# A change to a kernel

A Trainium2 kernel in Tile for eight cores. Each change is traced through the code before it is run; then its result is given, and at the end why.

## The reference

~~~python
import math
import jax, jax.numpy as jnp
from jax import lax
import numpy as np
D_MODEL = 1024
BATCH = 1
SEQ = 2048
DEPTH = 1
N_HEADS = 16
HEAD_DIM = D_MODEL // N_HEADS
N_MIXERS = 2
CHUNK = 64
LEFT_CHUNKS = 8
BAND = (LEFT_CHUNKS + 1) * CHUNK
REL_CLIP = 128
N_REL = (CHUNK - 1) + REL_CLIP + 1
Q_BLOCK = 128
D_FF = int(math.ceil(D_MODEL * 8 / 3 / 256) * 256)
N_A_LAYERS = (DEPTH + N_MIXERS - 1) // N_MIXERS
RMS_EPS = 1e-6
kernel_name = "hybrid_chunkattn_stickbreak_trunk"
def rms_norm(x, g):
    xf = x.astype(jnp.float32)
    y = xf * lax.rsqrt(jnp.mean(xf * xf, axis=-1, keepdims=True) + RMS_EPS)
    return (y * g.astype(jnp.float32)).astype(x.dtype)
def split_heads(h, w_qkv):
    b, s, _ = h.shape
    qkv = (h @ w_qkv).reshape(b, s, 3, N_HEADS, HEAD_DIM)
    qkv = jnp.transpose(qkv, (2, 0, 3, 1, 4))
    return qkv[0], qkv[1], qkv[2]
def merge_heads(o):
    b, h, s, d = o.shape
    return jnp.transpose(o, (0, 2, 1, 3)).reshape(b, s, h * d)
def chunk_relpos_attention(h, w_qkv, w_o, rel_bias):
    b, s, _ = h.shape
    n_chunks = s // CHUNK
    q, k, v = split_heads(h, w_qkv)
    i_idx = np.arange(CHUNK)[:, None]
    j_idx = np.arange(BAND)[None, :]
    rel = np.clip(LEFT_CHUNKS * CHUNK + i_idx - j_idx, -(CHUNK - 1), REL_CLIP) + (CHUNK - 1)
    bias = jnp.take(rel_bias, jnp.asarray(rel, dtype=jnp.int32), axis=1).astype(jnp.float32)
    scale = 1.0 / math.sqrt(HEAD_DIM)
    outs = []
    for c in range(n_chunks):
        k0 = max(0, (c - LEFT_CHUNKS) * CHUNK)
        k1 = (c + 1) * CHUNK
        n_keys = k1 - k0
        q_blk = q[:, :, c * CHUNK:(c + 1) * CHUNK]
        sc = jnp.einsum('bhqd,bhkd->bhqk', q_blk, k[:, :, k0:k1]).astype(jnp.float32) * scale
        sc = sc + bias[None, :, :, BAND - n_keys:]
        p = jax.nn.softmax(sc, axis=-1).astype(v.dtype)
        outs.append(jnp.einsum('bhqk,bhkd->bhqd', p, v[:, :, k0:k1]))
    o = jnp.concatenate(outs, axis=2)
    return merge_heads(o) @ w_o
def stick_breaking_attention(h, w_qkv, w_o):
    b, s, _ = h.shape
    q, k, v = split_heads(h, w_qkv)
    scale = 1.0 / math.sqrt(HEAD_DIM)
    outs = []
    for qb in range(s // Q_BLOCK):
        n_keys = (qb + 1) * Q_BLOCK
        q_blk = q[:, :, qb * Q_BLOCK:(qb + 1) * Q_BLOCK]
        z = jnp.einsum('bhqd,bhkd->bhqk', q_blk, k[:, :, :n_keys]).astype(jnp.float32) * scale
        t_pos = qb * Q_BLOCK + np.arange(Q_BLOCK)
        causal = jnp.asarray((np.arange(n_keys)[None, :] < t_pos[:, None])[None, None])
        log_keep = jnp.where(causal, jax.nn.log_sigmoid(-z), 0.0)
        suffix = lax.cumsum(log_keep, axis=3, reverse=True) - log_keep
        a = jnp.where(causal, jnp.exp(jax.nn.log_sigmoid(z) + suffix), 0.0).astype(v.dtype)
        outs.append(jnp.einsum('bhqk,bhkd->bhqd', a, v[:, :, :n_keys]))
    o = jnp.concatenate(outs, axis=2)
    return merge_heads(o) @ w_o
def swiglu(h, w_gate, w_up, w_down):
    return (jax.nn.silu(h @ w_gate) * (h @ w_up)) @ w_down
def setup_float32(seed: int = 0) -> dict:
    key = jax.random.key(0)
    ks = jax.random.split(key, 12)
    d, f = D_MODEL, D_FF
    nrm = lambda k, shape, fan: jax.random.normal(k, shape, jnp.float32) * (fan ** -0.5)
    gain = lambda k: 1.0 + 0.02 * jax.random.normal(k, (DEPTH, d), jnp.float32)
    return {
        "x": jax.random.normal(ks[0], (BATCH, SEQ, d), jnp.float32),
        "g_pre_mix": gain(ks[1]),
        "g_post_mix": gain(ks[2]),
        "w_qkv": nrm(ks[3], (DEPTH, d, 3 * d), d),
        "w_o": nrm(ks[4], (DEPTH, d, d), d),
        "rel_bias": 0.5 * jax.random.normal(ks[5], (N_A_LAYERS, N_HEADS, N_REL), jnp.float32),
        "g_pre_ffn": gain(ks[6]),
        "g_post_ffn": gain(ks[7]),
        "w_gate": nrm(ks[8], (DEPTH, d, f), d),
        "w_up": nrm(ks[9], (DEPTH, d, f), d),
        "w_down": nrm(ks[10], (DEPTH, f, d), f),
    }
def reference_float32(x, g_pre_mix, g_post_mix, w_qkv, w_o, rel_bias, g_pre_ffn, g_post_ffn, w_gate, w_up, w_down):
    for i in range(DEPTH):
        h = rms_norm(x, g_pre_mix[i])
        if i % N_MIXERS == 0:
            m = chunk_relpos_attention(h, w_qkv[i], w_o[i], rel_bias[i // N_MIXERS])
        else:
            m = stick_breaking_attention(h, w_qkv[i], w_o[i])
        x = x + rms_norm(m, g_post_mix[i])
        h = rms_norm(x, g_pre_ffn[i])
        x = x + rms_norm(swiglu(h, w_gate[i], w_up[i], w_down[i]), g_post_ffn[i])
    return x
_drawn_inputs = setup_float32
def setup_float32(seed=0):
    import zlib
    import numpy as np
    out = dict(_drawn_inputs(seed))
    spreads = {}
    factors = {'g_post_mix': 3.414, 'g_pre_ffn': 3.305, 'g_post_ffn': 4.957}
    for name, (base, spread) in spreads.items():
        noise = np.random.default_rng([zlib.crc32(name.encode()), seed]).standard_normal(out[name].shape)
        drawn = base * np.exp(spread * noise) if base else spread * noise
        out[name] = __import__('jax').numpy.asarray(drawn.astype(out[name].dtype))
    for name, factor in factors.items():
        out[name] = (out[name] * factor).astype(out[name].dtype)
    return out
def setup_inputs():
    return {k: jnp.asarray(v).astype(jnp.bfloat16) for k, v in setup_float32(0).items()}
def reference(**inputs):
    out = reference_float32(**{k: v.astype(jnp.float32) for k, v in inputs.items()})
    return jax.tree.map(lambda v: v.astype(jnp.bfloat16), out)
~~~

## The kernel

This version passes the check below.

~~~python
import numpy as np
import concourse.bass as bass
import concourse.tile as tile
from concourse import mybir
from concourse.libnrt import (
    PhysicalAddress,
    get_dma_mask_from_physical,
    logical_to_physical_core_id,
)
BF = mybir.dt.bfloat16
F32 = mybir.dt.float32
ACT = mybir.ActivationFunctionType
ALU = mybir.AluOpType
EPS = 1e-6
H = 16
FF = 2816
NF = 22
FORCE = 0
def input_shard_spec():
    return {"x": (None, ("core_a", "core_b", "hbm"), None)}
def _peer(arm, r):
    lg = arm.logical - arm.logical % 8 + r
    me = logical_to_physical_core_id(arm.logical, arm.node_id_4, trn_type="TRN2")
    phys = logical_to_physical_core_id(lg, arm.node_id_4, trn_type="TRN2")
    pa = PhysicalAddress.from_phys(phys)
    return dict(
        pid=pa.pnc,
        routing_id=pa.rid,
        dma_engine_mask=get_dma_mask_from_physical(me, phys),
    )
def _inc(arm, src):
    lg = arm.logical - arm.logical % 8 + src
    me = logical_to_physical_core_id(arm.logical, arm.node_id_4, trn_type="TRN2")
    phys = logical_to_physical_core_id(lg, arm.node_id_4, trn_type="TRN2")
    return bin(get_dma_mask_from_physical(phys, me)).count("1")
def kernel(tc, ins, outs):
    nc = tc.nc
    out = outs[0]
    x_d, wqkv_d, wo_d = ins["x"], ins["w_qkv"], ins["w_o"]
    GROUPS = [list(range(8))]
    POOL, SP = mybir.EngineType.Pool, mybir.EngineType.SP
    from contextlib import ExitStack
    es = ExitStack()
    with es:
        sb = es.enter_context(tc.sbuf_pool(name="sb", bufs=1))
        dr = es.enter_context(
            tc.tile_pool(name="dr", bufs=1, space=bass.MemoryType.DRAM)
        )
        ps = es.enter_context(tc.psum_pool(name="ps", bufs=1))
        def T(name, shape, dtype, offset):
            return sb.tile(shape, dtype, name=name, offset=offset)
        WK, WV, WQ, WO, GA, UP, REST = 0, 16384, 32768, 49152, 65536, 110592, 155648
        cur = [REST]
        def R(name, shape, dtype):
            n = int(np.prod(shape[1:])) * (2 if dtype == BF else 4)
            o = cur[0]
            cur[0] += (n + 31) // 32 * 32
            t = T(name, shape, dtype, o)
            return t
        wk = T("wk", [128, 8, 1024], BF, WK)
        wv = T("wv", [128, 8, 1024], BF, WV)
        wq = T("wq", [128, 8, 1024], BF, WQ)
        wo = T("wo", [128, 8, 1024], BF, WO)
        x_sb = R("x_sb", [128, 2, 1024], BF)
        act0_off = cur[0]
        cur[0] += 5632
        hT = T("hT", [128, 8, 256], BF, act0_off)
        x2 = [x_sb[:, i, :] for i in range(2)]
        gpm = R("gpm", [128, 1024], BF)
        qbd_off = cur[0]
        qbd = R("qbd", [128, 2, 8, 2, 128], BF)
        kt_own = R("kt_own", [128, 8, 256], BF)
        kt_halo = R("kt_halo", [128, 2, 8, 256], BF)
        v_own = R("v_own", [128, 2, H, 65], BF)
        v_halo = R("v_halo", [128, 2, 2, H, 65], BF)
        eb_off = cur[0]
        eb = R("eb", [128, H, 2, 128], BF)
        ident = R("ident", [128, 128], BF)
        anti = R("anti", [128, 128], BF)
        gT = R("gT", [128, 16], F32)
        stat = R("stat", [128, 72], F32)
        mhalf = R("mhalf", [128, 1], F32)
        cnt = R("cnt", [128, 6], F32)
        flag = R("flag", [1, 1], mybir.dt.int32)
        b191 = R("b191", [128, H], BF)
        pass
        def after(inst, *others):
            for o in others:
                tc.add_manual_dep(
                    inst.ins, o.ins.name,
                    mybir.DependencyInfo(mybir.DependencyClass.Sync, mybir.DependencyReason.DATA),
                    reason="bound the loads in flight",
                )
        stream = []
        def load(dst, src, ahead=2, behind=None):
            d = nc.sync.dma_start(out=dst, in_=src)
            if behind is None and len(stream) >= ahead:
                behind = stream[-ahead]
            if behind is not None:
                after(d, behind)
            stream.append(d)
            return d
        rb = T("rb", [H, 192], BF, GA)
        ext = T("ext", [H, 384], BF, GA + 512)
        nb = T("nb", [H, 1], F32, GA + 2048)
        graw = T("graw", [16, 128], BF, GA + 4096)
        x_v = x_d[0].rearrange("(t p) c -> p t c", p=128)
        wqkv_v = wqkv_d[0].rearrange("(k p) c -> p k c", p=128)
        nc.sync.dma_start(out=x_sb[:, 0, :], in_=x_v[:, 0, :])
        nc.scalar.dma_start(out=x_sb[:, 1, :], in_=x_v[:, 1, :])
        nc.sync.dma_start(
            out=graw[0:8, :], in_=ins["g_pre_mix"][0].rearrange("(a b) -> a b", b=128)
        )
        nc.scalar.dma_start(
            out=graw[8:16, :], in_=ins["g_pre_ffn"][0].rearrange("(a b) -> a b", b=128)
        )
        for k0 in range(0, 8, 2):
            load(wk[:, k0 : k0 + 2, :], wqkv_v[:, k0 : k0 + 2, 1024:2048], 99)
        nc.gpsimd.dma_start(out=rb[:], in_=ins["rel_bias"][0])
        warm = T("warm", [128, 128], BF, UP + 4096)
        nc.vector.memset(warm[:], 0.0)
        nc.vector.memset(mhalf[:], -0.5)
        nc.vector.memset(kt_halo[:], 0.0)
        nc.vector.memset(v_halo[:, 0], 0.0)
        nc.gpsimd.memset(ext[:], 1.0)
        wps = ps.tile([128, 128], F32, name="wps", tag="acc", bufs=2)
        for _ in range(23):
            nc.tensor.matmul(wps[:], lhsT=warm[:], rhs=warm[:], start=True, stop=True)
        nc.gpsimd.memset(anti[:], 0.0)
        nc.gpsimd.affine_select(
            out=anti[:], in_=anti[:], compare_op=ALU.not_equal, fill=1.0, base=-127,
            pattern=[[1, 128]], channel_multiplier=1,
        )
        nc.gpsimd.memset(ident[:], 0.0)
        nc.gpsimd.affine_select(
            out=ident[:], in_=ident[:], compare_op=ALU.not_equal, fill=1.0, base=0,
            pattern=[[-1, 128]], channel_multiplier=1,
        )
        nc.gpsimd.memset(v_halo[:, 1], 0.0)
        nstat = [0]
        rstd_last = []
        def st_col():
            c = nstat[0]
            nstat[0] += 1
            return stat[:, c : c + 1]
        def rstd_of(last, first=None):
            r, e = st_col(), st_col()
            if first is None:
                nc.gpsimd.tensor_scalar(e, last, EPS, None, ALU.add)
            else:
                f = st_col()
                nc.gpsimd.tensor_scalar(f, first, EPS, None, ALU.add)
                nc.gpsimd.tensor_tensor(e, last, f, ALU.add)
            rstd_last[:] = [nc.gpsimd.tensor_tensor(r, e, mhalf[:], ALU.pow)]
            return r
        sq = [T(f"sq{t}", [128, 1024], BF, UP + 2048 * t) for t in range(2)]
        dg = [T(f"dg{t}", [128, 128], F32, UP + 4608 + 512 * t) for t in range(2)]
        ones = T("ones", [128, 128], F32, UP + 5632)
        nc.vector.memset(ones[:], 1.0)
        ms = [st_col(), st_col()]
        nc.scalar.activation(sq[0][:], x_sb[:, 0, :], ACT.Square, scale=1.0 / 32, accum_out=ms[0])
        tps = {}
        for t in range(2):
            for k0 in (0, 4):
                tps[t, k0] = tp = ps.tile(
                    [128, 4, 128], F32, name="tp", tag="st", bufs=4
                )
                for k in range(4):
                    nc.tensor.matmul(
                        tp[:, k, :], lhsT=x_sb[:, t, (k0 + k) * 128 : (k0 + k + 1) * 128],
                        rhs=anti[:], start=True, stop=True,
                    )
            if t == 0:
                gps = ps.tile([128, 512], F32, name="gps", tag="o", bufs=2)
                nc.tensor.matmul(gps[:, 0:16], lhsT=graw[:], rhs=ident[0:16, 0:16], start=True, stop=True)
                nc.vector.tensor_copy(gT[:], gps[:, 0:16])
        for t in range(2):
            dve_h = nc.vector.tensor_tensor(
                hT[:, 0:4, t * 128 : (t + 1) * 128], tps[t, 0][:],
                gT[:, 0:4].unsqueeze(2).to_broadcast([128, 4, 128]), ALU.mult,
            )
        for t in range(2):
            for k in range(4):
                act_h = nc.scalar.activation(
                    hT[:, 4 + k, t * 128 : (t + 1) * 128], tps[t, 4][:, k], ACT.Copy,
                    scale=gT[:, 4 + k : 5 + k],
                )
        sq_1 = nc.vector.scalar_tensor_tensor(
            sq[1][:], x_sb[:, 1, :], 1.0 / 1024, x_sb[:, 1, :], ALU.mult, ALU.mult, accum_out=ms[1]
        )
        after(sq_1, dve_h)
        rs = [rstd_of(m) for m in ms]
        after(nc.vector.tensor_scalar(nb[:], rb[:, 191:192], -1.0, None, ALU.mult), sq_1)
        after(nc.scalar.activation(ext[:, 64:256], rb[:], ACT.Exp, bias=nb[:], scale=1.0), act_h)
        nc.gpsimd.tensor_copy(ext[:, 0:64], ext[:, 64:65].to_broadcast([H, 64]))
        ext_d = dr.tile([H, 384], BF, name="ext_d")
        nc.gpsimd.dma_start(out=ext_d[:], in_=ext[:])
        nc.gpsimd.memset(cnt[:], 0.0)
        gap = T("gap", [H, 192], F32, GA + 8192)
        junk = T("junk", [H, 192], F32, GA + 9216)
        def count(v, lo, hi, c):
            o = junk if v.shape[0] == H else junkl
            nc.vector.scalar_tensor_tensor(o[:], v, lo, v, ALU.max, ALU.is_equal, accum_out=cnt[0 : v.shape[0], c : c + 1])
            nc.vector.scalar_tensor_tensor(o[:], v, hi, v, ALU.min, ALU.is_equal, accum_out=cnt[0 : v.shape[0], c + 1 : c + 2])
        one = st_col()
        nc.gpsimd.memset(one, 1.0)
        for k0 in range(0, 8, 2):
            load(wv[:, k0 : k0 + 2, :], wqkv_v[:, k0 : k0 + 2, 2048:3072], 3)
        load(wq[:, :, 0:512], wqkv_v[:, :, 0:512], 3)
        load(wq[:, :, 512:1024], wqkv_v[:, :, 512:1024], 1)
        exd = ext_d[:]
        for h0 in (0, 8):
            load(
                eb[:, h0 : h0 + 8],
                bass.AP(exd.tensor, exd.offset + 384 * h0, [[1, 128], [384, 8], [1, 256]]),
                99,
            )
        nc.gpsimd.memset(v_own[:, :, :, 64:65], 1.0)
        kacc = [
            ps.tile([128, 2, 256], F32, name="kacc", tag="acc" if j < 2 else "st", bufs=2 if j < 2 else 4) for j in range(4)
        ]
        for k0 in range(0, 8, 2):
            for dt in range(8):
                for k in range(k0, k0 + 2):
                    nc.tensor.matmul(
                        kacc[dt // 2][:, dt % 2, :], lhsT=wk[:, k, dt * 128 : (dt + 1) * 128],
                        rhs=hT[:, k, :], start=(k == 0 and dt % 2 == 0), stop=(k == 7), skip_group_check=True,
                    )
        rps = ps.tile([128, 512], F32, name="rps", tag="o", bufs=2)
        rcol = R("rcol", [128, 2], F32)
        rbc = R("rbc", [128, 256], F32)
        for t in range(2):
            after(nc.vector.tensor_scalar(dg[t][:], anti[:], rs[t], None, ALU.mult), sq_1)
            nc.tensor.matmul(rps[:, t * 128 : (t + 1) * 128], lhsT=ones[:], rhs=dg[t][:], start=True, stop=True)
            nc.tensor.matmul(rps[:, 256 + t : 257 + t], lhsT=dg[t][:], rhs=ones[:, 0:1], start=True, stop=True)
        nc.vector.tensor_copy(rbc[:], rps[:, 0:256])
        nc.vector.tensor_copy(rcol[:], rps[:, 256:258])
        for j in range(4):
            kt_last = nc.vector.tensor_tensor(
                kt_own[:, 2 * j : 2 * j + 2, :], kacc[j][:], rbc[:].unsqueeze(1).to_broadcast([128, 2, 256]), ALU.mult
            )
        vacc = {}
        for i, (t, n) in enumerate(((0, 0), (0, 1), (1, 0), (1, 1))):
            vacc[t, n] = ps.tile([128, 512], F32, name="va", tag="st" if i < 2 else "acc", bufs=4 if i < 2 else 2)
        for k0 in range(0, 8, 2):
            for t, n in ((0, 0), (0, 1), (1, 0), (1, 1)):
                for k in range(k0, k0 + 2):
                    nc.tensor.matmul(
                        vacc[t, n][:], lhsT=hT[:, k, t * 128 : (t + 1) * 128],
                        rhs=wv[:, k, n * 512 : (n + 1) * 512], start=(k == 0), stop=(k == 7),
                    )
        for t, n in ((0, 0), (0, 1), (1, 0), (1, 1)):
            nc.scalar.activation(
                v_own[:, t, n * 8 : (n + 1) * 8, 0:64], vacc[t, n][:].rearrange("p (h d) -> p h d", d=64),
                ACT.Copy, scale=rcol[:, t : t + 1],
            )
        after(nc.vector.tensor_scalar(gap[:], rb[:], nb[:], None, ALU.add), kt_last)
        count(gap[:], -40.0, 40.0, 4)
        wg = T("wg", [128, 8, FF], BF, GA)
        wu = T("wu", [128, 8, FF], BF, UP)
        pieces = []
        for a in (0, 4):
            pieces.append((kt_own[:, a : a + 4, :], kt_halo, lambda d, a=a: kt_halo[:, d, a : a + 4, :]))
        for t in range(2):
            pieces.append((v_own[:, t], v_halo, lambda d, t=t: v_halo[:, d, t]))
        with tc.collective(
            replica_groups=GROUPS, shared_outs=[kt_halo[:], v_halo[:]], sems=4, alternate_barrier_sems=True
        ) as cc:
            for arm in tc.SwitchCoreId([POOL], n=256):
                rank = arm.logical % 8
                if rank == 7:
                    cc.wait_entry_barrier(synchronizes=[kt_halo[:], v_halo[:]])
                for i, (own, _, slot) in enumerate(pieces):
                    for d in (1, 2):
                        if rank + d < 8:
                            cc.remote_dma(
                                slot(2 - d), own, remote_sem=cc.sems[i], **_peer(arm, rank + d),
                            )
                for i, (_, _, slot) in enumerate(pieces):
                    inc = sum(_inc(arm, rank - d) for d in (1, 2) if rank - d >= 0)
                    if inc:
                        cc.wait_inc(
                            cc.sems[i], inc, acquire=[slot(0), slot(1)], expected_ns=(5000, 5000, 7000, 7000)[i]
                        )
        PB = [
            T(f"P{j}", [128, 2, 5, 2, 128], BF, WV + 5120 * j if j < 3 else WK + 5120 * (j - 3)) for j in range(5)
        ]
        On = T("On", [128, 1024], BF, WK + 10240)
        OT = T("OT", [128, 8, 128], BF, WK + 12288)
        mg = T("mg", [128, 1024], BF, WK + 14336)
        linv = [R(f"linv{i}", [128, H], F32) for i in range(2)]
        th = [R(f"th{j}", [128, 2, 128], F32) for j in range(2)]
        junkl = R("junkl", [128, H], BF)
        assert cur[0] <= 212863 and nstat[0] <= 72, cur[0]
        def q_proj(m):
            qa = ps.tile([128, 512], F32, name="qa", tag="acc", bufs=2)
            for k in range(8):
                nc.tensor.matmul(
                    qa[:, 0:256], lhsT=wq[:, k, m * 128 : (m + 1) * 128], rhs=hT[:, k, :],
                    start=(k == 0), stop=(k == 7),
                )
            qv = qa[:, 0:256].rearrange("p (t q) -> p t q", q=128)[:, :, ::-1]
            rv = rbc[:].rearrange("p (t q) -> p t q", q=128)[:, :, ::-1]
            last = nc.vector.scalar_tensor_tensor(qbd[:, :, m, 0, :], qv, 0.125, rv, ALU.mult, ALU.mult)
            return last
        def kt_tile(i, m):
            if i < 4:
                return kt_halo[:, i // 2, m, (i % 2) * 128 : (i % 2 + 1) * 128]
            return kt_own[:, m, (i - 4) * 128 : (i - 3) * 128]
        def v_tile(i, h):
            if i < 4:
                return v_halo[:, i // 2, i % 2, h, :]
            return v_own[:, i - 4, h, :]
        npb = [0]
        pbuf = {}
        def scores(qt, m):
            pair = PB[npb[0] // 2 % 5]
            npb[0] += 1
            P = pbuf[qt, m] = pair[:, m % 2]
            half = [slice(0, 64), slice(64, 128)]
            s = [ps.tile([128, 4, 128], F32, name="s", tag="st", bufs=4) for a in range(2)]
            for t in (3, 2, 1, 0):
                for a in range(2):
                    nc.tensor.matmul(
                        s[a][:, t], lhsT=kt_tile(qt + t + 1, m)[half[a]], rhs=qbd[half[a], qt, m, 0],
                        start=True, stop=True,
                    )
            for a in range(2):
                nc.scalar.activation(P[:, 1:5, a], s[a][:], ACT.Exp)
            ebv = eb[:, 2 * m : 2 * m + 2, ::-1, :].rearrange("p h t q -> p t h q")
            nc.vector.tensor_tensor(P[:, 3:5], P[:, 3:5], ebv, ALU.mult)
            if m % 2 == 0:
                return
            s = [ps.tile([128, 2, 128], F32, name="s", tag="st", bufs=4) for a in range(2)]
            for i in range(2):
                for a in range(2):
                    nc.tensor.matmul(
                        s[a][:, i], lhsT=kt_tile(qt, m - 1 + i)[half[a]], rhs=qbd[half[a], qt, m - 1 + i, 0],
                        start=True, stop=True,
                    )
            for a in range(2):
                nc.scalar.activation(pair[:, :, 0, a], s[a][:], ACT.Exp)
            nc.gpsimd.memset(pair[64:128, :, 0, :, 64:128], 0.0)
        ops = {}
        def pv(qt, m):
            P = pbuf[qt, m]
            if m % 2 == 0:
                ops[qt] = ps.tile([128, 4, 65], F32, name="o", tag="o", bufs=2)
            o = ops[qt]
            for a in range(2):
                for i, t in enumerate((3, 4, 1, 2, 0)):
                    nc.tensor.matmul(
                        o[:, 2 * (m % 2) + a, :], lhsT=P[:, t, a, :], rhs=v_tile(qt + t, 2 * m + a),
                        start=(i == 0), stop=(i == 4),
                    )
            if m % 2:
                g = m // 2
                lv = linv[qt][:, 4 * g : 4 * g + 4]
                nc.vector.reciprocal(lv, o[:, :, 64:65].rearrange("p h o -> p (h o)"))
                nc.vector.tensor_tensor(
                    On[:, g * 256 : (g + 1) * 256].rearrange("p (h d) -> p h d", d=64),
                    o[:, :, 0:64], lv.unsqueeze(2).to_broadcast([128, 4, 64]), ALU.mult,
                )
        def out_steps(qt, On, OT, mg):
            for half in range(2):
                tp = ps.tile([128, 4, 128], BF, name="tpo", tag="acc", bufs=2)
                for k in range(4):
                    nc.tensor.transpose(tp[:, k, :], On[:, (4 * half + k) * 128 : (4 * half + k + 1) * 128], ident[:])
                nc.vector.tensor_copy(OT[:, 4 * half : 4 * half + 4], tp[:])
                yield
            parts = []
            for n in range(2):
                ma = ps.tile([128, 512], F32, name="ma", tag="acc", bufs=2)
                for k in range(8):
                    nc.tensor.matmul(
                        ma[:], lhsT=OT[:, k, :], rhs=wo[:, k, n * 512 : (n + 1) * 512],
                        start=(k == 0), stop=(k == 7),
                    )
                c = st_col()
                sl = slice(n * 512, (n + 1) * 512)
                nc.scalar.activation(h2[:, sl], ma[:], ACT.Square, scale=1.0 / 32, accum_out=c)
                nc.vector.tensor_tensor(mg[:, sl], ma[:], gpm[:, sl], ALU.mult)
                parts.append(c)
                if n == 0:
                    yield
            r = rstd_of(parts[1], parts[0])
            nc.vector.scalar_tensor_tensor(x2[qt], mg, r, x_sb[:, qt, :], ALU.mult, ALU.add)
            c = st_col()
            nc.scalar.activation(h2[:], x2[qt], ACT.Square, scale=1.0 / 32, accum_out=c)
            r2 = rstd_of(c)
            nc.vector.tensor_scalar(h2[:], x2[qt], r2, None, ALU.mult)
        def out_proj(*args):
            for _ in out_steps(*args):
                pass
        def ffn_in(qt):
            for half in range(2):
                tp2 = ps.tile([128, 4, 128], BF, name="tp2", tag="acc", bufs=2)
                for k in range(4):
                    nc.tensor.transpose(tp2[:, k, :], h2[:, (4 * half + k) * 128 : (4 * half + k + 1) * 128], ident[:])
                nc.vector.tensor_tensor(
                    h2T[qt][:, 4 * half : 4 * half + 4], tp2[:],
                    gT[:, 8 + 4 * half : 12 + 4 * half].unsqueeze(2).to_broadcast([128, 4, 128]), ALU.mult,
                )
        nth = [0]
        def ffn_up(rt, j):
            tag = "acc" if (rt, j) < (0, 3) else "st"
            a = ps.tile([128, 2, 2, 128], F32, name="gu", tag=tag, bufs=2 if tag == "acc" else 4)
            for gi, w in enumerate((wg, wu)):
                for c in range(2):
                    f = 2 * j + c
                    for k in range(8):
                        nc.tensor.matmul(
                            a[:, gi, c, :], lhsT=w[:, k, f * 128 : (f + 1) * 128], rhs=h2T[rt][:, k, :],
                            start=(k == 0), stop=(k == 7),
                        )
            t = th[nth[0] % 2]
            nth[0] += 1
            nc.scalar.activation(t[:], a[:, 0], ACT.Tanh, scale=0.5)
            nc.vector.scalar_tensor_tensor(t[:], t[:], 1.0, a[:, 0], ALU.add, ALU.mult)
            nc.vector.scalar_tensor_tensor(
                act[rt][:, 2 * j : 2 * j + 2, :], t[:], 0.5, a[:, 1], ALU.mult, ALU.mult
            )
        def with_true_max():
            for t in range(2):
                nc.sync.dma_start(out=x_sb[:, t, :], in_=x_v[:, t, :])
            a0 = act[0][:].rearrange("p a b -> p (a b)")
            a1 = act[1][:].rearrange("p a b -> p (a b)")
            fon = [a0[:, 0:1024], a0[:, 1024:2048]]
            P = a0[:, 2048:2688]
            PT = a1[:, 2048:2688].rearrange("p (t q) -> p t q", q=128)
            tab = a1[:, 0:2048].rearrange("p (h t k) -> p h t k", h=8, t=2)
            frb, fext = a0[0:H, 2048:2240], a0[0:H, 2240:2624]
            rbd = ins["rel_bias"][0]
            nc.sync.dma_start(out=frb, in_=rbd)
            nc.sync.dma_start(
                out=b191[:], in_=bass.AP(rbd.tensor, rbd.offset + 191, [[0, 128], [192, H]]),
                allow_slow_non_contiguous=True,
            )
            nc.vector.tensor_copy(fext[:, 64:256], frb)
            nc.vector.tensor_copy(fext[:, 0:64], frb[:, 0:1].to_broadcast([H, 64]))
            nc.vector.tensor_copy(fext[:, 256:384], frb[:, 191:192].to_broadcast([H, 128]))
            fext_d = dr.tile([H, 384], BF, name="fext_d")
            nc.sync.dma_start(out=fext_d[:], in_=fext)
            fd = fext_d[:]
            far = stat[:, nstat[0] : nstat[0] + H]
            nstat[0] += H
            nc.vector.tensor_copy(far, b191[:])
            absent = []
            for slot in range(2):
                c = st_col()
                nc.vector.tensor_scalar(c, v_halo[:, slot, 0, 0, 64:65], -1.0, 3e38, ALU.add, ALU.mult)
                absent.append(c)
            here = st_col()
            nc.vector.memset(here, 0.0)
            ma, mb = st_col(), st_col()
            for g in range(2):
                nc.sync.dma_start(
                    out=tab, in_=bass.AP(fd.tensor, fd.offset + 384 * 8 * g, [[1, 128], [384, 8], [1, 256]])
                )
                for qt in range(2):
                    for hh in range(8):
                        h = 8 * g + hh
                        m, a = h // 2, h % 2
                        sa = ps.tile([128, 4, 128], F32, name="sa", tag="st", bufs=4)
                        sc = ps.tile([128, 4, 128], F32, name="sc", tag="st", bufs=4)
                        for t in range(5):
                            s_t = sa[:, t] if t < 4 else sc[:, 0]
                            nc.tensor.matmul(
                                s_t, lhsT=qbd[64 * a : 64 * a + 64, qt, m, 0, :],
                                rhs=kt_tile(qt + t, m)[64 * a : 64 * a + 64], start=True, stop=True
                            )
                        for t in range(5):
                            s_t = sa[:, t] if t < 4 else sc[:, 0]
                            mk = absent[(qt + t) // 2] if qt + t < 4 else here
                            if t < 3:
                                nc.vector.tensor_scalar(s_t, s_t, far[:, h : h + 1], mk, ALU.add, ALU.add)
                            else:
                                nc.vector.scalar_tensor_tensor(s_t, s_t, mk, tab[:, hh, 4 - t], ALU.add, ALU.add)
                        nc.vector.memset(sa[64:128, 0, 64:128], -3e38)
                        nc.vector.memset(sc[0:64, 0, 0:64], -3e38)
                        nc.vector.tensor_reduce(ma, sa[:].rearrange("p t k -> p (t k)"), mybir.AxisListType.X, ALU.max)
                        nc.vector.tensor_reduce(mb, sc[:, 0], mybir.AxisListType.X, ALU.max)
                        nc.vector.tensor_scalar(ma, ma, mb, -1.0, ALU.max, ALU.mult)
                        nc.scalar.activation(P[:, 0:512], sa[:].rearrange("p t k -> p (t k)"), ACT.Exp, bias=ma)
                        nc.scalar.activation(P[:, 512:640], sc[:, 0], ACT.Exp, bias=ma)
                        pt = ps.tile([128, 8, 128], BF, name="pt", tag="acc", bufs=2)
                        for t in range(5):
                            nc.tensor.transpose(pt[:, t], P[:, t * 128 : (t + 1) * 128], ident[:])
                        nc.vector.tensor_copy(PT, pt[:, 0:5])
                        o = ps.tile([128, 4, 65], F32, name="fo", tag="acc", bufs=2)
                        for t in range(5):
                            nc.tensor.matmul(
                                o[:, 0], lhsT=PT[:, t], rhs=v_tile(qt + t, h), start=(t == 0), stop=(t == 4)
                            )
                        lv = linv[qt][:, h : h + 1]
                        nc.vector.reciprocal(lv, o[:, 0, 64:65])
                        nc.vector.tensor_scalar(fon[qt][:, h * 64 : h * 64 + 64], o[:, 0, 0:64], lv, None, ALU.mult)
            for qt in range(2):
                out_proj(
                    qt, fon[qt], a1[:, 0:1024].rearrange("p (k q) -> p k q", q=128), a1[:, 1024:2048]
                )
                ffn_in(qt)
            for qt in range(2):
                for j in range(NF // 2):
                    ffn_up(qt, j)
        def wdt(f):
            return (wd_k[:, f] if f < 8 else wd_v[:, f - 8] if f < 16 else wd_q[:, f - 16])
        order = list(range(16, NF)) + list(range(8, 16)) + list(range(8))
        def down_mms(rt, n, ya):
            for i, f in enumerate(order):
                nc.tensor.matmul(
                    ya[:], lhsT=act[rt][:, f, :], rhs=wdt(f)[:, n * 512 : (n + 1) * 512],
                    start=(i == 0), stop=(i == NF - 1),
                )
        def ffn_down(rt, ya_done=None):
            parts = []
            for n in range(2):
                sl = slice(n * 512, (n + 1) * 512)
                if n == 0 and ya_done is not None:
                    ya = ya_done
                else:
                    ya = ps.tile([128, 512], F32, name="ya", tag="acc", bufs=2)
                    down_mms(rt, n, ya)
                c = st_col()
                nc.scalar.activation(junk3[:, sl], ya[:], ACT.Square, scale=1.0 / 32, accum_out=c)
                nc.vector.tensor_tensor(yg[:, sl], ya[:], gpf[:, sl], ALU.mult)
                parts.append(c)
            r = rstd_of(parts[1], parts[0])
            for n in range(2):
                sl = slice(n * 512, (n + 1) * 512)
                nc.vector.scalar_tensor_tensor(oo[rt][:, sl], yg[:, sl], r, x2[rt][:, sl], ALU.mult, ALU.add)
        def gather(rt):
            out_v = out[0].rearrange("(r t p) c -> p r t c", t=2, p=128)
            with tc.collective(
                replica_groups=GROUPS, shared_outs=[recv[rt][:]], sems=14, alternate_barrier_sems=True
            ) as cc:
                for arm in tc.SwitchCoreId([POOL, SP, mybir.EngineType.Activation], n=256):
                    rank = arm.logical % 8
                    if rank:
                        for n in range(2):
                            cc.remote_dma(
                                recv[rt][:, rank - 1, n], oo[rt][:, n * 512 : (n + 1) * 512],
                                remote_sem=cc.sems[2 * rank - 2 + n], **_peer(arm, 0),
                            )
                    else:
                        cc.wait_entry_barrier(synchronizes=[recv[rt][:]])
                        nc.sync.dma_start(out=out_v[:, 0, rt], in_=oo[rt][:])
                        for n in range(2):
                            for i, s in enumerate((6, 7, 4, 1, 5, 2, 3)):
                                cc.wait_inc(cc.sems[2 * s - 2 + n], _inc(arm, s), acquire=[recv[rt][:, s - 1, n]])
                                eng = nc.sync if (i + n) % 2 else nc.scalar
                                eng.dma_start(
                                    out=out_v[:, s, rt, n * 512 : (n + 1) * 512], in_=recv[rt][:, s - 1, n]
                                )
        for m in range(8):
            q_last = q_proj(m)
            if m == 1:
                wo_v = wo_d[0].rearrange("(k p) c -> p k c", p=128)
                for k0 in (0, 4):
                    after(load(wo[:, k0 : k0 + 4], wo_v[:, k0 : k0 + 4], 1 if k0 == 0 else 2), q_last)
                load(gpm[:], ins["g_post_mix"][0].partition_broadcast(128))
                g_v = ins["w_gate"][0].rearrange("(k p) c -> p k c", p=128)
                u_v = ins["w_up"][0].rearrange("(k p) c -> p k c", p=128)
                for c0 in range(0, FF, 352):
                    load(wg[:, :, c0 : c0 + 352], g_v[:, :, c0 : c0 + 352])
                    load(wu[:, :, c0 : c0 + 352], u_v[:, :, c0 : c0 + 352])
                nc.vector.memset(eb[0:64, :, 0, 0:64], 0.0)
            if m >= 3:
                scores(0, m - 3)
        scores(0, 5)
        pv(0, 0)
        pv(0, 1)
        scores(0, 6)
        pv(0, 2)
        scores(0, 7)
        pv(0, 3)
        pv(0, 4)
        pv(0, 5)
        h2 = T("h2", [128, 1024], BF, WQ + 12288)
        h2T = [T("h2T0", [128, 8, 128], BF, WQ + 14336), None]
        act = [T("act0", [128, NF, 128], BF, act0_off), None]
        d_v = ins["w_down"][0].rearrange("(f p) c -> p f c", p=128)
        wd_q = T("wd_q", [128, 6, 1024], BF, WQ)
        for f in range(0, 6, 2):
            load(wd_q[:, f : f + 2], d_v[:, 16 + f : 18 + f])
        scores(1, 0)
        pv(0, 6)
        pv(0, 7)
        scores(1, 1)
        steps = out_steps(0, On[:], OT[:], mg[:])
        scores(1, 2)
        next(steps)
        next(steps)
        scores(1, 3)
        next(steps)
        scores(1, 4)
        for _ in steps:
            pass
        pv(1, 0)
        scores(1, 5)
        pv(1, 1)
        pv(1, 2)
        scores(1, 6)
        pv(1, 3)
        pv(1, 4)
        scores(1, 7)
        pv(1, 5)
        ffn_in(0)
        ffn_up(0, 0)
        pv(1, 6)
        pv(1, 7)
        ffn_up(0, 1)
        ffn_up(0, 2)
        ju = 3
        out_proj(1, On[:], OT[:], mg[:])
        h2T[1] = T("h2T1", [128, 8, 128], BF, eb_off + 5632)
        for j in range(ju, 9):
            ffn_up(0, j)
        ffn_in(1)
        wd_v = T("wd_v", [128, 8, 1024], BF, WV)
        for f in range(0, 8, 2):
            load(wd_v[:, f : f + 2], d_v[:, 8 + f : 10 + f])
        wd_k = T("wd_k", [128, 8, 1024], BF, WK)
        for f in range(0, 8, 2):
            load(wd_k[:, f : f + 2], d_v[:, f : f + 2])
        act[1] = T("act1", [128, NF, 128], BF, eb_off)
        ffn_up(0, 9)
        ffn_up(0, 10)
        count(linv[0][:], 1e-25, 1e10, 0)
        count(linv[1][:], 1e-25, 1e10, 2)
        fps = ps.tile([128, 512], F32, name="fps", tag="o", bufs=2)
        nc.tensor.matmul(fps[0:1, 0:6], lhsT=one, rhs=cnt[:], start=True, stop=True)
        tot = st_col()
        nc.vector.tensor_reduce(tot[0:1], fps[0:1, 0:6], mybir.AxisListType.X, ALU.add)
        nc.vector.tensor_scalar(flag[:], tot[0:1], float(4 * 128 * H + 2 * 192 * H + FORCE), None, ALU.not_equal)
        for j in range(NF // 2):
            ffn_up(1, j)
        ya_first = ps.tile([128, 512], F32, name="ya_first", tag="o", bufs=2)
        down_mms(0, 0, ya_first)
        unsafe = nc.values_load(flag[0:1, 0:1], min_val=0, max_val=1)
        with tc.If(unsafe == 1, preferred_fallthrough_block=True):
            with_true_max()
            down_mms(0, 0, ya_first)
        recv = [T("recv0", [128, 7, 2, 512], BF, WO), None]
        gpf = T("gpf", [128, 1024], BF, qbd_off + 5632)
        load(gpf[:], ins["g_post_ffn"][0].partition_broadcast(128), 99)
        oo = [T(f"oo{i}", [128, 1024], BF, qbd_off + 7680 + 2048 * i) for i in range(2)]
        yg = T("yg", [128, 1024], BF, qbd_off + 11776)
        junk3 = T("junk3", [128, 1024], BF, qbd_off + 13824)
        ffn_down(0, ya_first)
        gather(0)
        recv[1] = T("recv1", [128, 7, 2, 512], BF, GA)
        ffn_down(1)
        gather(1)
~~~

## The check

Each version is built for the chip and then run in the instruction-level simulator with its race detector on. The run must end, and the outputs must be finite and agree with the reference within bounds. A version can fail by a data race, a semaphore race, a deadlock, NaN or inf, wrong values, a read of memory that it has not written, or a refusal by the build. The simulator fills memory that was never written with NaN and refuses most reads of bytes that still belong to an earlier tile. Tile gives a tile its slot at its first write; tiles of one tag take their slots in the order in which the code first writes them, while other ready work may be reordered; a deadlock over slots is found when the kernel is built.

## Change 1, to the kernel above

~~~diff
--- before.py
+++ after.py
@@ -213,7 +213,7 @@
             load(
                 eb[:, h0 : h0 + 8],
                 bass.AP(exd.tensor, exd.offset + 384 * h0, [[1, 128], [384, 8], [1, 256]]),
-                99,
+                1 + h0 // 8,
             )
         nc.gpsimd.memset(v_own[:, :, :, 64:65], 1.0)
         kacc = [
@@ -259,12 +259,10 @@
         wg = T("wg", [128, 8, FF], BF, GA)
         wu = T("wu", [128, 8, FF], BF, UP)
         pieces = []
-        for a in (0, 4):
-            pieces.append((kt_own[:, a : a + 4, :], kt_halo, lambda d, a=a: kt_halo[:, d, a : a + 4, :]))
-        for t in range(2):
-            pieces.append((v_own[:, t], v_halo, lambda d, t=t: v_halo[:, d, t]))
+        pieces.append((kt_own[:], kt_halo, lambda d: kt_halo[:, d]))
+        pieces.append((v_own[:], v_halo, lambda d: v_halo[:, d]))
         with tc.collective(
-            replica_groups=GROUPS, shared_outs=[kt_halo[:], v_halo[:]], sems=4, alternate_barrier_sems=True
+            replica_groups=GROUPS, shared_outs=[kt_halo[:], v_halo[:]], sems=2, alternate_barrier_sems=True
         ) as cc:
             for arm in tc.SwitchCoreId([POOL], n=256):
                 rank = arm.logical % 8
@@ -280,7 +278,7 @@
                     inc = sum(_inc(arm, rank - d) for d in (1, 2) if rank - d >= 0)
                     if inc:
                         cc.wait_inc(
-                            cc.sems[i], inc, acquire=[slot(0), slot(1)], expected_ns=(5000, 5000, 7000, 7000)[i]
+                            cc.sems[i], inc, acquire=[slot(0), slot(1)], expected_ns=(5000, 7000)[i]
                         )
         PB = [
             T(f"P{j}", [128, 2, 5, 2, 128], BF, WV + 5120 * j if j < 3 else WK + 5120 * (j - 3)) for j in range(5)
@@ -552,30 +550,27 @@
                                 eng.dma_start(
                                     out=out_v[:, s, rt, n * 512 : (n + 1) * 512], in_=recv[rt][:, s - 1, n]
                                 )
-        for m in range(8):
-            q_last = q_proj(m)
-            if m == 1:
-                wo_v = wo_d[0].rearrange("(k p) c -> p k c", p=128)
-                for k0 in (0, 4):
-                    after(load(wo[:, k0 : k0 + 4], wo_v[:, k0 : k0 + 4], 1 if k0 == 0 else 2), q_last)
-                load(gpm[:], ins["g_post_mix"][0].partition_broadcast(128))
-                g_v = ins["w_gate"][0].rearrange("(k p) c -> p k c", p=128)
-                u_v = ins["w_up"][0].rearrange("(k p) c -> p k c", p=128)
-                for c0 in range(0, FF, 352):
-                    load(wg[:, :, c0 : c0 + 352], g_v[:, :, c0 : c0 + 352])
-                    load(wu[:, :, c0 : c0 + 352], u_v[:, :, c0 : c0 + 352])
-                nc.vector.memset(eb[0:64, :, 0, 0:64], 0.0)
-            if m >= 3:
-                scores(0, m - 3)
-        scores(0, 5)
+        q_proj(0)
+        q_proj(1)
+        scores(0, 0)
+        q_last = q_proj(2)
+        wo_v = wo_d[0].rearrange("(k p) c -> p k c", p=128)
+        for k0 in (0, 4):
+            after(load(wo[:, k0 : k0 + 4], wo_v[:, k0 : k0 + 4], 1 if k0 == 0 else 2), q_last)
+        load(gpm[:], ins["g_post_mix"][0].partition_broadcast(128))
+        g_v = ins["w_gate"][0].rearrange("(k p) c -> p k c", p=128)
+        u_v = ins["w_up"][0].rearrange("(k p) c -> p k c", p=128)
+        for c0 in range(0, FF, 352):
+            load(wg[:, :, c0 : c0 + 352], g_v[:, :, c0 : c0 + 352])
+            load(wu[:, :, c0 : c0 + 352], u_v[:, :, c0 : c0 + 352])
+        nc.vector.memset(eb[0:64, :, 0, 0:64], 0.0)
+        for m in range(1, 6):
+            scores(0, m)
+            q_proj(m + 2)
+        scores(0, 6)
+        scores(0, 7)
         pv(0, 0)
         pv(0, 1)
-        scores(0, 6)
-        pv(0, 2)
-        scores(0, 7)
-        pv(0, 3)
-        pv(0, 4)
-        pv(0, 5)
         h2 = T("h2", [128, 1024], BF, WQ + 12288)
         h2T = [T("h2T0", [128, 8, 128], BF, WQ + 14336), None]
         act = [T("act0", [128, NF, 128], BF, act0_off), None]
@@ -584,26 +579,30 @@
         for f in range(0, 6, 2):
             load(wd_q[:, f : f + 2], d_v[:, 16 + f : 18 + f])
         scores(1, 0)
+        pv(0, 2)
+        pv(0, 3)
+        scores(1, 1)
+        pv(0, 4)
+        pv(0, 5)
+        scores(1, 2)
         pv(0, 6)
         pv(0, 7)
-        scores(1, 1)
+        scores(1, 3)
         steps = out_steps(0, On[:], OT[:], mg[:])
-        scores(1, 2)
         next(steps)
         next(steps)
-        scores(1, 3)
+        scores(1, 4)
         next(steps)
-        scores(1, 4)
+        scores(1, 5)
         for _ in steps:
             pass
         pv(1, 0)
-        scores(1, 5)
         pv(1, 1)
+        scores(1, 6)
         pv(1, 2)
-        scores(1, 6)
         pv(1, 3)
+        scores(1, 7)
         pv(1, 4)
-        scores(1, 7)
         pv(1, 5)
         ffn_in(0)
         ffn_up(0, 0)
~~~

### Trace

1. Hunks in diff order.
 - `load(eb...)`: `ahead` goes from 99 to 1, then 2. It touches the `stream` list and the start time of the two `eb` loads.
 - `pieces`: four entries become two, `kt_own[:]` to `kt_halo[:, d]` and `v_own[:]` to `v_halo[:, d]`. `sems` goes from 4 to 2.
 - `expected_ns`: the tuple shrinks to two entries.
 - Query phase: `q_proj` and `scores` are interleaved anew. The `wo`, `gpm`, `wg`, `wu` loads and `nc.vector.memset(eb[0:64, :, 0, 0:64], 0.0)` move. It touches `qbd`, `PB[0..3]`, `eb`, tags "acc" and "st".
 - `pv` of tile 0 is moved later, around the `scores(1, m)`. It touches `PB`, `On`, tag "o".
 - The `scores(1, ·)`, `steps` and `pv(1, ·)` order changes.

2. `eb` loads. Before them `stream` holds 4 `wk`, 4 `wv` and 2 `wq` loads, 10 entries. For `h0 = 0`, ahead is 1, so `stream[-1]` is the second `wq` load. For `h0 = 8`, ahead is 2, and after the append `stream[-2]` is again the second `wq` load. Could a cycle arise? The `wq` load depends only on earlier loads, and `wq` does not read `eb`. The next `wo` load with ahead 1 waits for the second `eb` load, again a backward edge. The source `ext_d` is written by `nc.gpsimd.dma_start(out=ext_d[:], in_=ext[:])` earlier in the program, and that RAW edge stands. Closed.

3. Collective shapes. `kt_halo` is [128, 2, 8, 256], so `kt_halo[:, d]` is [128, 8, 256], equal to `kt_own`. `v_halo` is [128, 2, 2, 16, 65], so `v_halo[:, d]` is [128, 2, 16, 65], equal to `v_own`. With `slot(2 - d)`, d = 1 writes slot 1 and d = 2 writes slot 0, as `kt_tile` reads (`i // 2`: tiles 0,1 come from two ranks back, tiles 2,3 from one back). The lambdas no longer capture a loop variable, so no late binding arises.

4. Collective semaphores. `i` runs 0, 1 with `sems=2` and a two-entry `expected_ns`, all in range. Rank 0 sends two DMAs per piece and waits for none (`inc` = 0). Rank 1 receives one per piece. Rank 4 receives from 3 and 2, and `inc` is the sum of the two mask counts. Rank 7 sends none and takes the entry barrier. Each semaphore counts one piece, and the wait is for the full total, so no partial total can satisfy it. `acquire=[slot(0), slot(1)]` covers all of `kt_halo` for i = 0 and all of `v_halo` for i = 1, so later reads are ordered. Closed by those two slots.

5. Query phase, availability of `qbd`. The order is q0, q1, s0, q2, then s1, q3, s2, q4, s3, q5, s4, q6, s5, q7, s6, s7. `scores(0, m)` reads `qbd[..., m, 0]`, and an odd m also reads m − 1. s0 needs q0; s3 needs q2 and q3, and q4 has been done; s7 needs q6 and q7, both done. No read precedes its write. `range(1, 6)` with `q_proj(m + 2)` gives q3 to q7, so all eight are projected.

6. The mask memset. Formerly it stood in the `m == 1` branch, while the first `scores(0, 0)` came at `m == 3`. Now the printed order is `scores(0, 0)`, `q_last = q_proj(2)`, the loads, then `nc.vector.memset(eb[0:64, :, 0, 0:64], 0.0)`. Does `scores(0, 0)` read those bytes? Its line is `ebv = eb[:, 2 * m : 2 * m + 2, ::-1, :]...` followed by `nc.vector.tensor_tensor(P[:, 3:5], P[:, 3:5], ebv, ALU.mult)`. With m = 0 it reads heads 0 and 1, both t planes, all 128 partitions. The reversal pairs `P[:, 4]`, the query tile's own keys, with plane 0 of `eb`. So the masked block is read for heads 0 and 1 before it is zeroed.

7. Could the scheduler put the memset first? The multiply is traced first, so the memset is a write after a read of the same tile and is made to follow it. Nothing is unordered, so this is no race: it is a fixed read of the unmasked values.

8. Are the unmasked values already zero, or otherwise harmless? `hT` is formed with `rhs=anti`, so its tokens are reversed: key partition p holds token 127 − p of the tile, while `qv` reverses the queries back. Partitions 0..63 are the second chunk's keys, and query columns 0..63 are the first chunk. In the reference the keys end at `k1 = (c + 1) * CHUNK`, so this block must be absent. The loaded value is `eb[p, h, q] = ext[h, p + q]`, with p + q from 0 to 126. `ext[:, 64:256]` is exp(rel_bias − b191), and `ext[:, 0:64]` copies column 64. All are positive, near exp of a difference of values with spread 0.5, so not zero.

9. Is the block masked again elsewhere? The only other mask is `nc.gpsimd.memset(pair[64:128, :, 0, :, 64:128], 0.0)`, on plane 0, the oldest tile. `pv(0, 0)` uses t = 4 over all 128 partitions. The ones column of `v_own` puts the extra weights into the denominator too, so the result stays finite and normalised over 64 future keys too many.

10. Size of the error. On every core, the first 64 rows of query tile 0 are hit in heads 0 and 1: a quarter of all rows, 2 of 16 heads. With 576 proper keys, 64 foreign ones shift a head's output by roughly a third of its size (about √64/√576). On core 0 there are 64 proper keys, so half the weight is foreign. Two of sixteen heads give about a tenth error in the mixed row, more on core 0. `g_post_mix` is scaled by 3.414, so the mixer outweighs x, and the FFN adds to it. That is far above bf16 rounding.

11. Does the slow path rescue it? `flag` counts `linv` within 1e-25..1e10 and the bias gap within ±40. The extra positive terms keep `linv` in range, so `with_true_max` is not entered.

12. `PB` reuse. `npb // 2 % 5` gives pairs 0..3 for tile 0, pair 4 for s(1,0) and s(1,1), and pair 0 for s(1,2), s(1,3), traced after pv(0,0) and pv(0,1). Pair 1 is rewritten by s(1,4) after pv(0,2) and pv(0,3). Pair 2 is rewritten by s(1,6) after pv(0,4) and pv(0,5). Closed.

13. `On`, `wd_q` and tags. `out_steps(0)` is created after pv(0,7), and its transposes of `On` are traced before pv(1,1) rewrites `On`. The `wd_q` load over `wq` follows q7. Each `pv(1, m)` follows its pair's odd `scores`: pv(1,4) follows s(1,5). "o" still sees one tile per pair of `pv`, and each `qa` is drained by its own `scalar_tensor_tensor`. No slot cycle is seen.

14. Weighing. The only fault is that of step 6, certain on every schedule: heads 0 and 1 of query tile 0 use an unmasked diagonal block. The build and the run should complete with finite output. The forecast is wrong values; the remaining doubt is the width of the unstated bounds.

Verdict before the run: it gives wrong values (chance of passing: 5 in 100).

### Result

The version gave wrong values.

~~~text
AssertionError: relative error 6.997007e-02 > 2e-2
assert 0.06997006718901104 < 0.02
~~~

## Trying a fix

Step 6 found this fault: `scores(0, 0)` multiplies by `eb` before `nc.vector.memset(eb[0:64, :, 0, 0:64], 0.0)` clears heads 0 and 1. That explains the message's 6.997007e-02, above the bound 2e-2. The memset has to be traced before the first `scores`.

~~~diff
--- before.py
+++ after.py
@@ -553,4 +553,5 @@
         q_proj(0)
         q_proj(1)
+        nc.vector.memset(eb[0:64, :, 0, 0:64], 0.0)
         scores(0, 0)
         q_last = q_proj(2)
@@ -564,5 +565,4 @@
             load(wg[:, :, c0 : c0 + 352], g_v[:, :, c0 : c0 + 352])
             load(wu[:, :, c0 : c0 + 352], u_v[:, :, c0 : c0 + 352])
-        nc.vector.memset(eb[0:64, :, 0, 0:64], 0.0)
         for m in range(1, 6):
             scores(0, m)
~~~

Both `eb` loads are traced earlier, so the memset follows them, and every multiply by `eb` now follows the memset. No tile, count or semaphore changes. The memset may wait on VectorE for the loads, but those depend on no later VectorE work, so no cycle arises. The run already reached the comparison, which leaves only a second value error, and the recounted `PB`, `On` and `qbd` orders show none. Chance of passing: 94 in 100.

The patched version passed the check.

The pass confirms step 6: with only the memset moved, the values agree within bounds, though the patched version was not run on a chip. The patch cures the fault and keeps the new interleaving. It gives up letting the first `eb` multiply go ahead of the second `eb` load, since the memset spans all 16 heads. Another place is `pair[0:64, :, 4, :, 0:64]`, masked beside the memset of plane 0; that line is reached only for odd m, so the mask there must cover both halves of `pair`.

## Why change 1 failed

The rule comes from the code and from Tile keeping conflicting accesses to one tile in the order written: a mask must be written before the first read that needs its bytes cleared. What protected these lines was the gap between the `m == 1` branch, which held the memset, and the guard `if m >= 3`, which held back the first `scores`. A chip would compute the same wrong result, because the order is fixed by the code (not run).

The trace in hindsight. The forecast was right, and by the real cause. Step 6 decided it, with step 7 excluding a race and step 8 showing that the block is not already zero. The result settles step 14's doubt about the bounds; step 10's tenth for a mixed row was a rough estimate of the right order, not a derivation. The patched version changed only the memset's place and passed, which bears out the closures in steps 2 to 5, 12 and 13 as far as the check reaches. Step 9's "only other mask" holds for the fast path alone: `with_true_max` masks the same block with `nc.vector.memset(sc[0:64, 0, 0:64], -3e38)`, but by step 11 that path is not entered.

To carry over. When a change interleaves producers and consumers earlier, find every in-place fix-up of a shared table, such as a mask memset, and check that it still precedes the first read. Tile orders a read and a later write of the same bytes as written, so a late mask gives no race report, only wrong values.
